# A change to a kernel

A Trainium2 kernel in Tile. Each change is traced through the code before it is run; then its result is given, and at the end why.

## The inputs

From the reference program:

~~~python
D_MODEL = 1024
BATCH = 1
SEQ = 512
DEPTH = 2
CHUNK = 64
Q_BLOCK = 128
D_MIX = D_MODEL
N_HEADS = 8
QK_NOPE = 64
QK_ROPE = 32
QK_DIM = QK_NOPE + QK_ROPE
V_DIM = 64
Q_LORA = 384
KV_LORA = 256
ATTN_W = N_HEADS * V_DIM
CONV_W = D_MIX - ATTN_W
CONV_K = 31
D_FF = 2816
ROPE_THETA = 10000.0
EPS = 1e-6
IN_COLS = Q_LORA + KV_LORA + QK_ROPE + 2 * CONV_W
kernel_name = "hymba_mla_conformer_conv_macaron"
_drawn_inputs = setup_inputs
def setup_inputs(seed: int = 0) -> dict:
    key = jax.random.key(seed)
    ks = jax.random.split(key, 24)
    L, D, F = DEPTH, D_MODEL, D_FF
    def w(k, shape, fan_in):
        return jax.random.normal(k, shape, jnp.float32) * (fan_in ** -0.5)
    def gain(k, shape):
        return 1.0 + 0.02 * jax.random.normal(k, shape, jnp.float32)
    def bias(k, shape):
        return 0.02 * jax.random.normal(k, shape, jnp.float32)
    return {
        "x": jax.random.normal(ks[0], (BATCH, SEQ, D), jnp.float32),
        "ffn1_norm": gain(ks[1], (L, D)),
        "ffn1_w_gate": w(ks[2], (L, D, F), D),
        "ffn1_w_up": w(ks[3], (L, D, F), D),
        "ffn1_w_down": w(ks[4], (L, F, D), F),
        "mix_norm": gain(ks[5], (L, D)),
        "w_in": w(ks[6], (L, D, IN_COLS), D),
        "q_latent_norm": gain(ks[7], (L, Q_LORA)),
        "w_uq": w(ks[8], (L, Q_LORA, N_HEADS * QK_DIM), Q_LORA),
        "kv_latent_norm": gain(ks[9], (L, KV_LORA)),
        "w_ukv": w(ks[10], (L, KV_LORA, N_HEADS * (QK_NOPE + V_DIM)), KV_LORA),
        "q_norm": gain(ks[11], (L, QK_DIM)),
        "k_norm": gain(ks[12], (L, QK_DIM)),
        "conv_w": w(ks[13], (L, CONV_K, CONV_W), CONV_K),
        "conv_b": bias(ks[14], (L, CONV_W)),
        "conv_ln_g": gain(ks[15], (L, CONV_W)),
        "conv_ln_b": bias(ks[16], (L, CONV_W)),
        "w_out": w(ks[17], (L, D_MIX, D), D_MIX),
        "ffn2_norm": gain(ks[18], (L, D)),
        "ffn2_w_gate": w(ks[19], (L, D, F), D),
        "ffn2_w_up": w(ks[20], (L, D, F), D),
        "ffn2_w_down": w(ks[21], (L, F, D), F),
        "post_norm": gain(ks[22], (L, D)),
    }
def setup_inputs(seed=0):
    import zlib
    import numpy as np
    out = dict(_drawn_inputs(seed))
    spreads = {}
    factors = {'ffn1_norm': 4.232,
     'mix_norm': 4.034,
     'q_latent_norm': 8.0,
     'kv_latent_norm': 8.0,
     'q_norm': 8.0,
     'k_norm': 8.0,
     'conv_ln_g': 4.113,
     'conv_ln_b': 4.689,
     'ffn2_norm': 5.259}
    for name, (base, spread) in spreads.items():
        noise = np.random.default_rng([zlib.crc32(name.encode()), seed]).standard_normal(out[name].shape)
        drawn = base * np.exp(spread * noise) if base else spread * noise
        out[name] = __import__('jax').numpy.asarray(drawn.astype(out[name].dtype))
    for name, factor in factors.items():
        out[name] = (out[name] * factor).astype(out[name].dtype)
    return out
~~~

## The kernel

This version passes the check below. Parts that the changes do not touch are left out, as marked.

~~~python
# ... lines 1 to 4 stand in the diff
from concourse._compat import with_exitstack
FP = mybir.dt.float32
FR = mybir.dt.float32r
BF = mybir.dt.bfloat16
I32 = mybir.dt.int32
AF = mybir.ActivationFunctionType
ALU = mybir.AluOpType
AX = mybir.AxisListType
P = 128
D = 1024
S = 512
L = 2
KD = D // P
NT = S // P
H = 8
DN = 64
# ... lines 21 to 28 left out
NF = F // P
EPS = 1e-6
WC = 1024
# ... lines 32 to 34 left out
HS = S // 2
RING = 35
WIDE = 6
NP = 3
NC = 3
CHUNKS = ((0, 2), (2, 5), (5, 8), (8, 11))
# ... lines 41 to 49 left out
SEQ = "q0 R c1 q1 q2 qo k kt tt uq uk c2 c3"
# ... lines 51 to 57 left out
WOG = 4
# ... lines 59 to 66 left out
APART = ("b21", "t3", "t4")
# ... lines 68 to 79 left out
def encoder_kernel(ctx: ExitStack, tc: tile.TileContext, xT, consts, vecs, rgain, wgu1, wd1, wdq1,
# ... lines 81 to 86 left out
    wpool = ctx.enter_context(tc.tile_pool(name="w", bufs=4))
# ... lines 88 to 90 left out
    def nm(s):
        uid[0] += 1
        return f"{s}{uid[0]}"
    def slot(dt=FP, w=S):
        return ring.tile([P, w], dt, tag="r", name=nm("r"))
    def tmp(w=S, dt=FP):
        return tmps.tile([P, w], dt, tag="t", name=nm("t"))
    def bank():
        return psum.tile([P, S], FP, tag="ps", name=nm("ps"))
    def behind(ins):
        stack = ExitStack()
        for i in ins:
            stack.enter_context(tc.issue_after(i))
        return stack
    def conv_bank():
        return psum.tile([P, S], FP, tag="cv", name=nm("cv"), bufs=1)
# ... lines 107 to 113 stand in the diff
    rg = cpool.tile([P, L, 2, DR], FP, name="rg")
    first_gain = cpool.tile([P, KD], FP, name="first_gain")
    A.dma_start(out=first_gain, in_=vecs[:, 0, VOFF["g1"][0]:VOFF["g1"][0] + KD])
    nc.sync.dma_start(out=x[:, 0, :], in_=xT[0])
    ident = cst[:, CID:CID + P]
    ones = cpool.tile([P, P], FP, name="ones")
    V.memset(ones, 1.0)
    A.activation(tiny("pre", 1), ones[:, 0:1], AF.Silu)
    awake = bank()
    for _ in range(WAKE):
        T.matmul(awake[:, 0:P], ones, ones, start=True, stop=True)
    minus_half = cpool.tile([P, H], FP, name="minus_half")
    V.memset(minus_half, -0.5)
    onesm = cpool.tile([P, P], FP, name="onesm")
    V.memset(onesm, 1.0 / CW)
    mrow = cpool.tile([P, P], BF, name="mrow")
# ... lines 130 to 137 left out
    def load_w(src, w, kind="", queue=None):
        raw = wpool.tile([P, WC], FP, tag="raw", name=nm("raw"), bufs=3)
        (queue or nc.sync).dma_start(out=raw[:, :w], in_=src)
        hi = part(0)
        order["cast"] = in_turn("h", lambda: A.copy(hi[:, :w], raw[:, :w]))
        lo = low()
        if kind == "sum":
            A.activation(lo[:, :w], raw[:, :w], AF.Copy, scale=-1.0)
            G.dma_start(out=lo[:, :w], in_=src, accum_op=ALU.add)
            return hi, lo
        e = G if kind in POOLW.split() else V
        in_turn(e, lambda: e.tensor_tensor(lo[:, :w], raw[:, :w], hi[:, :w].bitcast(FP), ALU.subtract))
        return hi, lo
    weights = wpool.tile([P, 2 * WN * WC + WOFF[1]], FR, name="weights", bufs=1)
    used, was = [0, 0], [False, False]
    def part(j, moved=False):
# ... lines 154 to 156 left out
        i = (j * WN + used[j] % WN) * WC + (WOFF[j] if moved else 0)
        used[j] += 1
        return weights[:, i:i + WC]
    turns = {}
    def in_turn(key, make):
        with tc.issue_after(turns[key]) if key in turns else nullcontext():
            turns[key] = make().ins
# ... lines 164 to 166 left out
    order = {}
    def ordered(name):
        return order[name]
    def mm3(o, lh, ll, rh, rl, first, last, free=False):
        T.matmul(o, lh, rh, start=first, stop=False, skip_group_check=free)
        T.matmul(o, lh, rl, start=False, stop=False, skip_group_check=free)
        order["mm"] = T.matmul(o, ll, rh, start=False, stop=last, skip_group_check=free).ins
        return order["mm"]
    def split(src, made=slot):
        hi, lo = made(FR), made(FR)
        order["high"] = A.copy(hi, src).ins
        order["evicted"] = V.tensor_tensor(lo, src, hi.bitcast(FP), ALU.subtract).ins
        return hi, lo
    def split_scaled(src, scale, w=S, p=P):
        hi, lo = slot(FR, w), slot(FR, w)
        order["split"] = A.activation(hi[:p], src, AF.Copy, scale=scale).ins
        order["scaled"] = V.scalar_tensor_tensor(lo[:p], src, scale, hi[:p].bitcast(FP), ALU.mult, ALU.subtract).ins
        return hi, lo
    def rsqrt(y, ve):
        return G.tensor_tensor(y, ve, minus_half[:, 0:y.shape[1]], ALU.pow).ins
    class Stats:
        def __init__(self):
            self.acc = self.tail = None
        def add(self, src, scale=1.0, last=False, eng=None, apart=False, into=None):
            if self.acc is None:
                self.acc = slot() if into is None else into
                A.activation(self.acc, src, AF.Square, scale=scale)
                return self.acc
            sq = tmp() if into is None else into
            A.activation(sq, src, AF.Square, scale=scale)
# ... lines 197 to 199 left out
            self.last = (eng or (V if last else G)).tensor_tensor(self.acc, self.acc, sq, ALU.add).ins
            return sq
        def add_scaled(self, sq, scale):
            if self.acc is None:
                self.acc = slot()
                V.tensor_scalar(self.acc, sq, scale, None, ALU.mult)
            else:
                self.last = V.scalar_tensor_tensor(self.acc, sq, scale, self.acc, ALU.mult, ALU.add).ins
        def sums(self, made=bank):
            ps = made()
            parts = [self.acc] + ([self.tail] if self.tail is not None else [])
            for part in parts:
                for t in range(NT):
                    order["sums"] = T.matmul(ps[:, t:t + 1], part[:, t * P:(t + 1) * P], ones[:, 0:1],
                                             start=part is self.acc and (t == 0 or len(parts) == 1),
                                             stop=part is parts[-1], skip_group_check=len(parts) > 1).ins
            return ps[:, 0:NT]
        def token(self, n, made=bank):
            self.ve = small.tile([P, NT], FP, tag="vtok", name=nm("vtok"), bufs=4)
            V.tensor_scalar(self.ve, self.sums(made), 1.0 / n, EPS, ALU.mult, ALU.add)
# ... lines 220 to 222 left out
    def spread(r, made=bank):
        ps = made()
        for t in range(NT):
            order["spread"] = T.transpose(ps[:, t * P:(t + 1) * P], r[:, t:t + 1].to_broadcast([P, P]), ident).ins
        return ps
    def spread_sb(r):
        ps = spread(r)
        R = slot()
        A.copy(R, ps)
        return R
    def group(o, w, rhs, ks, n, ts=slice(0, S), end=None):
        for k in ks:
            c = slice(k * P, (k + 1) * P)
            order["product"] = mm3(o, w[0][:, c], w[1][:, c], rhs[k][0][:, ts], rhs[k][1][:, ts], k == 0,
                                   k == (n - 1 if end is None else end))
    def groups(srcs, rhs, parts):
        ws = [load_w(src, WC) for src in srcs]
        os = [bank() for _ in srcs]
        for a, b in parts:
            for o, w in zip(os, ws):
                group(o, w, rhs, range(a, b), KD)
        return os
    def split_into(q, src, w=WC):
        hi = part(0, True)
        in_turn("h", lambda: A.copy(hi[:, :w], src[:, :w]))
        lo = low(True)
        order["lo"] = in_turn(V, lambda: V.tensor_tensor(lo[:, :w], src[:, :w], hi[:, :w].bitcast(FP), ALU.subtract))
        return hi, lo
    def ffn(l, gx, norm, wgu, wd, wdq, gain, done, w0=None, whole=True,
            late_rows=False):
        with tc.tile_pool(name="f", bufs=4) as fpool:
# ... lines 254 to 260 stand in the diff
            return fpool.tile([P, WC], FP, tag="fr", name=nm("fr"), bufs=4)
        def late():
            return wpool.tile([P, WC], FP, tag="raw", name=nm("raw"), bufs=3)
        def wide(t):
            return t.rearrange("p (j t) -> p j t", j=2)
        def quarters(w, n, first=False):
            a = quarter(), quarter() if first else late(), quarter(), quarter()
            for q in range(4):
                nc.sync.dma_start(out=a[q][:, :n], in_=w[q])
            return *a, late()
        def plain(os, ws, ks):
            for gu, o in enumerate(os):
                for k in ks if o is not None else ():
                    w = ws[k % 2]
                    c = slice(gu * 512 + k // 2 * P, gu * 512 + (k // 2 + 1) * P)
                    mm3(o, w[0][:, c], w[1][:, c], gx[k][0], gx[k][1], k == 0, k == KD - 1)
        def plain_first(os, ws):
            for k in KS:
                for gu, o in enumerate(os):
                    w = ws[k % 2]
                    c = slice(gu * 512 + k // 2 * P, gu * 512 + (k // 2 + 1) * P)
                    mm3(o, w[0][:, c], w[1][:, c], gx[k][0], gx[k][1], k == KS[0], k == KS[-1])
        def plain_out(os, R):
            t = tmp()
            V.tensor_tensor(t, os[0], R, ALU.mult)
            s = tmp()
            A.activation(s, t, AF.Silu)
            u = tmp()
            V.tensor_tensor(u, os[1], R, ALU.mult)
            V.tensor_tensor(u, u, s, ALU.mult)
            return split(u)
# ... lines 292 to 351 stand in the diff
                    for par, t in ((0, e), (1, o)):
                        m = 4 * i + 2 * j + par
                        V.scalar_tensor_tensor(t[:, j], x[:, m, :], gain[:, m:m + 1], R, ALU.mult, ALU.mult)
                        yield
                b11, b12, b21, b22 = (v[:, :, h * HS:(h + 1) * HS] for v in (e, o) for h in range(2))
                for n, src in (("b11", b11), ("b21", b21)):
                    X[n].append(halved(src, "xj" if n in APART else ""))
                    yield
                t3 = diff(b12, b22)
                yield
                t2 = diff(t3, b11)
                yield
                X["t2"].append(halved(t2))
                yield
                X["t3"].append(halved(t3, "xj"))
                yield
                t1 = diff(b11, b12)
                yield
                X["t1"].append(halved(t1))
                yield
                t4 = diff(b21, t2, ALU.add)
                yield
                X["t4"].append(halved(t4, "xj"))
                yield
                X["b22"].append(halved(b22, "xs" if i else ""))
                yield
        def product(o, w, n, start, stop):
            with tc.issue_after(order["pe"]):
                for gu in range(2):
                    for k in range(4):
                        hi, lo = X[n][k // 2]
                        t = slice(k % 2 * HS, (k % 2 + 1) * HS)
                        c = slice(gu * 512 + k * P, gu * 512 + (k + 1) * P)
                        last = mm3(o[:, gu * HS:(gu + 1) * HS], w[0][:, c], w[1][:, c], hi[:, t], lo[:, t],
                                   start and gu == 0 and k == 0, stop and k == 3, True)
            order["pe"] = last
        def copied(o, src):
            A.copy(o, src)
            return o
        def subtracted(w, src, n=WC):
            lo = fpool.tile([P, WC], FR, tag="ls", name=nm("ls"), bufs=2)
            A.activation(lo[:, :n], src[:, :n], AF.Copy, scale=-1.0)
            G.dma_start(out=lo[:, :n], in_=w, accum_op=ALU.add)
            return lo
        def summed(w, src, n=WC, lo=None):
            lo = subtracted(w, src, n) if lo is None else lo
            hi = part(0, True)
            in_turn("h", lambda: A.copy(hi[:, :n], src[:, :n]))
            return hi, lo
        def pair(p, quartered):
            a11, a12, a21, a22, s3 = quarters(wgu[l, p], WC, p == CHUNKS[0][1])
            bx, by, bz = bank(), bank(), bank()
            product(bx, split_into("a11", a11), "b11", True, True)
            a = copied(tmp(), bx)
            product(by, summed(wgu[l, p, 1], a12), "b21", True, True)
            with after("first"):
                V.tensor_tensor(s3, a11, a21, ALU.add)
                V.tensor_tensor(a21, a21, a22, ALU.add)
                V.tensor_tensor(a11, a11, a21, ALU.add)
                V.tensor_tensor(a12, a12, a11, ALU.add)
            V.tensor_tensor(a, a, by, ALU.add)
            s = tmp()
            A.activation(s[:, 0:HS], a[:, 0:HS], AF.Silu)
            V.tensor_tensor(s[:, 0:HS], s[:, 0:HS], a[:, HS:S], ALU.mult)
            product(bx, split_into("s2", a11), "t2", False, True)
            r2 = wide(fpool.tile([P, WC], FP, tag="e", name=nm("e"), bufs=1))
            copied(r2[:, 0], bx)
            product(bz, split_into("s3", s3), "t3", True, True)
            d = copied(tmp(), bz)
            product(bx, split_into("s1", a21), "t1", False, True)
            copied(r2[:, 1], bx)
            order["first"] = V.tensor_tensor(r2[:, 1], d, r2[:, 1], ALU.subtract).ins
            product(bz, summed(wgu[l, p, 3], a22), "t4", False, True)
            V.tensor_tensor(r2[:, 0], bz, r2[:, 0], ALU.subtract)
            s2 = tmp()
            s2v = s2.rearrange("p (h t) -> p h t", h=2)
            A.activation(s2v, r2[:, :, 0:HS], AF.Silu)
            V.tensor_tensor(s2v, s2v, r2[:, :, HS:S], ALU.mult)
            product(bx, split_into("s4", a12), "b22", False, True)
            A.activation(s[:, HS:S], bx[:, 0:HS], AF.Silu)
            V.tensor_tensor(s[:, HS:S], s[:, HS:S], bx[:, HS:S], ALU.mult)
            if not quartered:
                return [split(s), split(s2)]
            h0, h1 = slice(0, HS), slice(HS, S)
            b = slot(FR)
            A.copy(b[:, h0], s[:, h0])
            V.tensor_tensor(b[:, h1], s[:, h0], b[:, h0].bitcast(FP), ALU.subtract)
            b2 = split(s2)
            u, v = fpool.tile([P, S], FP, tag="u", name=nm("u"), bufs=1), tmp()
            V.tensor_tensor(u[:, h0], s[:, h1], s2[:, h1], ALU.subtract)
            order["u0"] = V.tensor_tensor(u[:, h1], u[:, h0], s[:, h0], ALU.subtract).ins
            V.tensor_tensor(v[:, h0], s[:, h0], s[:, h1], ALU.subtract)
            V.tensor_tensor(v[:, h1], s2[:, h0], u[:, h1], ALU.add)
            us = split(u)
            order["u"] = order["evicted"]
            vs = split(v)
            order["v"], order["vh"] = order["evicted"], order["high"]
# ... lines 449 to 499 stand in the diff
            V.tensor_tensor(s[:, HS:S], s[:, HS:S], bx[:, HS:S], ALU.mult)
            return out + [split(s), o2]
        def down(act, quarters_of, done=None):
            halves = isinstance(done, Finish)
            def rows_done(*ms):
                for m in ms if done and not halves else ():
                    done(m)
            np_ = len(act)
            n = 2 * np_ * P
            for g in range(2):
                a11, a12, a21, a22, s3 = quarters(quarters_of(g), n)
                px, py, pz = bank(), bank(), bank()
                def operand(src, name, q=None, lo=None):
                    return split_into(name, src, n) if q is None else summed(quarters_of(g)[q], src, n, lo)
                def products(o, w, name, start, rows=range(2)):
                    with tc.issue_after(order["pe"]):
                        for k in range(np_):
                            for i in rows:
                                c = slice((i * np_ + k) * P, (i * np_ + k + 1) * P)
                                last = mm3(o[:, i * HS:(i + 1) * HS], w[0][:, c], w[1][:, c], *act[k][name],
                                           start and k == 0 and i == 0, k == np_ - 1, True)
                    order["pe"] = last
                def times(o, src, name, start, q=None, lo=None):
                    products(o, operand(src, name, q, lo), name, start)
                def add(row, h, o, sign):
                    v = x[:, 4 * g + 2 * (1 - row):4 * g + 2 * (1 - row) + 2, h * HS:(h + 1) * HS]
                    return V.scalar_tensor_tensor(v, o.rearrange("p (m t) -> p m t", m=2), 0.5 * sign, v, ALU.mult,
                                                  ALU.add).ins
                if g and halves:
                    done.full(late(), fpool.tile([P, WC], FP, tag="e", name=nm("e"), bufs=1))
                times(px, a11, "b11", True)
                with after("u0"):
                    add(0, 0, px, 1)
                times(py, a12, "b21", True, 1)
                with after("u"):
                    add(0, 0, py, 1)
                with after("first") if g else nullcontext():
                    V.tensor_tensor(s3[:, :n], a11[:, :n], a21[:, :n], ALU.add)
                with after("first"):
                    V.tensor_tensor(a21[:, :n], a21[:, :n], a22[:, :n], ALU.add)
                    V.tensor_tensor(a11[:, :n], a11[:, :n], a21[:, :n], ALU.add)
                times(px, a11, "t2", False)
                order["second"] = add(1, 0, px, -1)
                with after("second" if g == 0 else "first"):
                    V.tensor_tensor(a12[:, :n], a12[:, :n], a11[:, :n], ALU.add)
                lo = subtracted(quarters_of(g)[3], a22, n)
                with after("u"):
                    times(pz, s3, "t3", True)
                add(1, 1, pz, 1)
                if g and halves:
                    add(1, 0, pz, 1)
                    times(py, a22, "t4", True, 3, lo)
                    add(1, 0, py, 1)
                    times(px, a21, "t1", False)
                    add(1, 1, px, -1)
                    w = operand(a12, "b22")
                    with tc.issue_after(turns[V]):
# ... lines 557 to 559 left out
                    for t in range(2):
                        with tc.issue_after(order["pe"]):
                            order["pe"] = done.turn(t, 0)
                    products(px, w, "b22", False, (0,))
                    with tc.issue_after(order["pe"]):
                        order["pe"] = done.sums(0)
                    products(px, w, "b22", False, (1,))
# ... lines 567 to 569 left out
                with after("v"), after("vh"):
                    times(px, a21, "t1", False)
                    order["first"] = add(1, 1, px, -1)
                    times(pz, a22, "t4", False, 3, lo)
                    add(1, 0, pz, 1)
                with after("v"), after("vh"):
                    times(px, a12, "b22", False)
                if g:
                    with tc.issue_after(turns[V]):
                        rows_done(*range(6))
                add(0, 1, px, 1)
            rows_done(6, 7)
        steps = None
        def scaled(os, R):
            nonlocal steps
            steps = operands(R)
# ... lines 586 to 592 stand in the diff
        for p0, p1 in CHUNKS:
            f0, fn = 2 * p0, 2 * (p1 - p0)
            last = p1 == NF // 2
            act = []
            for p in range(p0, p1):
# ... lines 598 to 604 stand in the diff
                        elif w0:
                            plain(os[r][:1], ws, range(KD))
                            plain([None] + os[r][1:], ws, range(KD // 2))
                            with tc.issue_after(order["mm"]):
                                norm()
                            with after("sums"):
                                plain([None] + os[r][1:], ws, range(KD // 2, KD))
                        elif late_rows:
                            for a, b in ((0, LS), (LS, KD)) if r else WHOLE:
                                if a == LS:
                                    with tc.issue_after(order["mm"]):
                                        norm()
# ... lines 617 to 623 stand in the diff
                                norm()
# ... lines 625 to 637 stand in the diff
                    for r in range(2):
                        ws = [load_w(wgu[l, p, 2 * r + q], WC) for q in range(2)]
                        o = [bank()]
                        if not (late_rows and not r):
                            o.append(bank())
                        if early and not r:
                            n = KD // 2 if late_rows else KD // 4
                            with tc.issue_after(order["mm"]):
                                plain(o[:1], ws, KS[:n])
                            with tc.issue_after(order["mm"]):
                                R = norm()
                            if late_rows:
                                o.append(bank())
                            with after("spread"):
                                plain(o[:1], ws, KS[n:])
                                plain([None] + o[1:], ws, range(KD))
                            scaled(os, R)
                        else:
                            plain(o, ws, range(KD))
                        advance(8)
                        act.append(plain_out(o, R))
                else:
                    order.setdefault("pe", order["mm"])
                    act += pair(p, whole or not last)
            if p0 and (whole or not last):
                c = (p0 - CHUNKS[0][1]) // NP
                down(act, lambda g: wdq[l, g, c], done if last else None)
                continue
            ahead = {}
            def block(m, queue=None):
                return load_w(wd[l, m, :, f0 * P:(f0 + fn) * P], fn * P, queue=queue)
            if p0 == 0:
                ks, ke = ((0, 1, 3), 2) if soon else (range(fn - 1), fn - 1)
                for m in range(3):
                    ahead[m] = bank(), block(m, G)
                    group(*ahead[m], act, ks, fn, end=ke)
                next_w = {3: block(3, G)}
            for m in range(KD):
# ... lines 676 to 682 left out
                if p0 == 0 and m + 4 < KD:
                    next_w[m + 4] = block(m + 4, G)
                    if m == 0:
                        order["low"] = turns[V]
                if p0 == 0:
                    advance(2)
                    if norm.after:
                        with tc.issue_after(order["evicted"]):
                            norm.after(m)
                with after("low") if m in ahead and m else nullcontext():
                    order["evicted"] = V.scalar_tensor_tensor(x[:, m, :], pd, 0.5, x[:, m, :], ALU.mult, ALU.add).ins
                if last:
                    done(m)
            if p0 == 0:
                advance(99)
    def gained(l, name, gx, g=None):
        g = vv(l, name) if g is None else g
        def f(m):
            gx.append(split_scaled(x[:, m, :], g[:, m:m + 1]))
        return f
    def mix(l, gx, norm, done):
        with tc.tile_pool(name="k", bufs=4) as kpool:
            mix_body(kpool, l, gx, norm, done)
    def mix_body(kpool, l, gx, norm, done):
        u, order, order_of = [], {}, ordered
        diag = kpool.tile([P, PT, Q], FP, tag="m", name=nm("m"), bufs=11)
        G.tensor_tensor(diag, cst[:, None, CI32:CI32 + Q].to_broadcast([P, PT, Q]),
                        vv(l, "cp")[:, :, None].to_broadcast([P, PT, Q]), ALU.mult)
        shifted = []
        def kept(dt=FP):
            return kpool.tile([P, S], dt, tag="m", name=nm("m"), bufs=11)
        ys = [kpool.tile([P, S], FP, tag=f"y{c}", name=nm("y"), bufs=1) if n else None for c, n in enumerate(TAPS)]
        def glu(pa, pg):
            tg = tmp()
            V.tensor_tensor(tg, pg, R, ALU.mult)
            sg = tmp()
            order["gate"] = A.activation(sg, tg, AF.Sigmoid).ins
            ta = tmp()
            V.tensor_tensor(ta, pa, R, ALU.mult)
            uc = kept()
            (G if GLUP else V).tensor_tensor(uc, ta, sg, ALU.mult)
            u.append(uc)
        def conv_in(c):
            pp = []
            for j in range(2):
                ps = bank()
                group(ps, load_w(wcv[l, 2 * c + j], WC, f"c{c}"), gx, range(KD), KD)
# ... lines 730 to 733 left out
            for i in range(4):
                v = slot()
                V.memset(v[:, 0:4], 0.0)
                for r in range(4):
                    nc.sync.dma_start(out=v[r * Q:(r + 1) * Q, r:], in_=u[c][i * Q:(i + 1) * Q, 0:S - r])
                shifted.append(v)
        def conv_pe():
            ps = bank()
            for a in range(PT // 4):
                for i in range(4):
                    T.matmul(ps[i * Q:(i + 1) * Q, 4 * a:], diag[:, 4 * a + i], shifted[i][:, 0:S - 4 * a],
# ... lines 745 to 751 left out
        ckl = [slot().rearrange("p (t c) -> p t c", t=2) for _ in range(NT // 2)]
# ... lines 753 to 758 left out
        def latent_q(j):
            nonlocal rm
            ps = bank()
            w = load_w(wql[l, j], WC, "q")
            if not j:
                turns[V] = summed
                group(ps, w, gx, range(QS), KD)
                with tc.issue_after(order_of("product")):
                    rm = norm()
            with tc.issue_after(order_of("sums")) if not j else nullcontext():
# ... lines 769 to 774 left out
        def latent_k():
            pk = [bank() for _ in range(NT)]
            for k0 in range(0, KD, 3):
                n = min(3, KD - k0)
                wh, wl = load_w(wkl[l, :, k0 * KW:(k0 + n) * KW], n * KW, "k")
# ... lines 780 to 785 left out
            for t in range(NT):
                A.copy(ckl[t // 2][:, t % 2], pk[t][:, :KVL])
                A.copy(cke[:, t], pk[t][:, KVL:KW])
                j = tmp()
                A.activation(j[:, :KVL], pk[t][:, :KVL], AF.Square, accum_out=ssl[:, t:t + 1])
                j = tmp()
                A.activation(j[:, :DR], pk[t][:, KVL:KW], AF.Square, accum_out=sspe[:, t:t + 1])
        tabs = []
        for side in range(2):
            tb = small.tile([P, 4, NT, 16], FP, tag=f"tab{side}", name=nm("tab"), bufs=1)
            for i, (o, h) in enumerate(((CCOS, 0), (CSIN, 1), (CSIN, 0), (CCOS, 1))):
                G.tensor_tensor(tb[:, i], cst[:, o:o + 64].rearrange("p (t j) -> p t j", t=NT),
# ... lines 798 to 800 left out
        def rope(v, tb, h):
# ... lines 802 to 805 left out
            s1, s2 = tmp(), tmp()
            for i, src in enumerate((x1, x2, x1, x2)):
                a = (s1, s2)[i // 2][:, i % 2 * w:(i % 2 + 1) * w]
                a = a.rearrange("p (t h j) -> p t h j", t=nt, h=h)
                V.tensor_tensor(a, src, tb[:, i, :, None, :].to_broadcast([P, nt, h, 16]), ALU.mult)
                m.append(a)
            V.tensor_tensor(x1, m[0], m[1], ALU.subtract)
            V.tensor_tensor(x2, m[2], m[3], ALU.add)
        def turn_latent_k():
            for j in range(2):
                ps = bank()
                for t in range(NT):
                    T.transpose(ps[:, t * P:(t + 1) * P], ckl[t // 2][:, t % 2, j * P:(j + 1) * P], ident)
# ... lines 819 to 885 left out
        rm, summed = None, norm.st.last
        for step in SEQ.split():
            if step == "R":
                R = norm()
# ... lines 890 to 895 left out
        at = []
# ... lines 897 to 950 left out
                (A.copy if eng == "A" else V.tensor_copy)(sb[:, 0:o], ps[:, 0:o])
# ... lines 952 to 1025 left out
        steps = [(m, k) for m in range(WOG) for k in range(3)] + [(m, 3) for m in range(WOG)]
# ... lines 1027 to 1062 left out
        for m0 in range(0, KD, WOG):
            ms = range(m0, min(m0 + WOG, KD))
            os = [bank() for _ in ms] if m0 else early
# ... lines 1066 to 1073 left out
    class Finish:
        def __init__(self, gp):
            self.gp, self.r = gp, []
            self.xg = {(m, h): x[:, m, h * HS:(h + 1) * HS] for m in range(KD) for h in range(2)}
            self.out = [[None, None] for _ in range(NT)]
# ... lines 1079 to 1104 left out
        def summed(self, ss, src, first, last):
            for n in range(2):
                for t in range(2):
                    i = T.matmul(ss[:, t:t + 1], src[n][:, t * P:(t + 1) * P], ones[:, 0:1],
                                 start=first and n == 0 and t == 0, stop=last and n == 1, skip_group_check=True)
            return i.ins
# ... lines 1111 to 1131 left out
        def __call__(self):
            opool = ctx.enter_context(tc.tile_pool(name="o", bufs=NT))
            last = order["pe"]
            for step in FINISH.split():
                with tc.issue_after(last):
                    if step[0] in "ab":
                        last = self.sums(int(step[1]), step[0])
                    else:
                        last = self.turn(int(step[0]), int(step[1]))
# ... lines 1141 to 1158 left out
    w0 = [(wpool.tile([P, WC], FP, tag="raw", name=nm("raw"), bufs=3), part(0), part(1)) for _ in range(2)]
    def half_w(q, gu):
        raw, hi, lo = (v[:, gu * 512:(gu + 1) * 512] for v in w0[q])
# ... lines 1162 to 1171 left out
    for o, src in ((vec, vecs), (cst, consts), (rg, rgain)):
        nc.sync.dma_start(out=o, in_=src)
    w0 = [w[1:] for w in w0]
# ... lines 1175 to 1191 left out
    class Norm:
        def __init__(self, st):
            self.st, self.r, self.after = st, None, None
# ... lines 1195 to 1200 left out
    for l in range(L):
# ... lines 1202 to 1211 left out
        if l + 1 < L:
# ... lines 1213 to 1226 left out
            class NormPost(Norm):
                def __call__(self):
# ... lines 1229 to 1239 left out
                    R = spread_sb(self.r)
# ... lines 1241 to 1251 left out
def kernel(**inputs):
# ... lines 1253 to 1317 left out
    args = [nc.dram_tensor(k, v.shape, mybir.dt.from_np(v.dtype), kind="ExternalInput").ap()
            for k, v in arrays.items()]
    args.append(nc.dram_tensor("out_x", (S, D), FP, kind="ExternalOutput").ap())
# ... lines 1321 to 1324 left out
~~~

## The check

Each version is built for the chip and then run in the instruction-level simulator with its race detector on. The run must end, and the outputs must be finite and agree with the reference within bounds. A version can fail by a data race, a semaphore race, a deadlock, NaN or inf, wrong values, a read of memory that it has not written, or a refusal by the build. The simulator fills memory that was never written with NaN and refuses most reads of bytes that still belong to an earlier tile. Tile gives a tile its slot at its first write; tiles of one tag take their slots in the order in which the code first writes them, while other ready work may be reordered; a deadlock over slots is found when the kernel is built. The race detector takes semaphore waits and drains, with what follows from them, as order. Queue order serves between TensorE's matmuls and transposes, except in the row-tile case below; on another engine it does not order a compute instruction's write after an earlier compute instruction's read, whatever the distance. It also counts as data races, when nothing orders them, two engines on one PSUM bank and 32-partition quadrant, reads included; two matmuls from different row tiles of one tiling mode into one bank and quadrant; and two Pool instructions in which different Q7 cores both read or both write the same 16 partitions, the cores being counted from each operand's start partition. A wait on an engine's compute instruction covers its earlier compute instructions. Most reads of SBUF or PSUM bytes last written under another tensor's name are refused, padding included.

## Change 1, to the kernel above

~~~diff
--- before.py
+++ after.py
@@ -1,4 +1,4 @@
-from contextlib import ExitStack, nullcontext
+from contextlib import ExitStack, contextmanager, nullcontext
 import concourse.bass as bass
 import concourse.tile as tile
 from concourse import mybir
@@ -107,7 +107,26 @@
     def tiny(tag, w, dt=FP):
         return small.tile([P, w], dt, tag=tag, name=nm(tag))
     small.tile([P, GAP], FP, tag="gap", name="gap", bufs=1)
-    V, A, G, T = nc.vector, nc.scalar, nc.gpsimd, nc.tensor
+    A, G, T = nc.scalar, nc.gpsimd, nc.tensor
+    class InOrder:
+        def __init__(self, engine):
+            self.engine, self.on, self.last = engine, False, None
+        def __getattr__(self, name):
+            f = getattr(self.engine, name)
+            if not self.on:
+                return f
+            def call(*args, **kwargs):
+                with tc.issue_after(self.last) if self.last is not None else nullcontext():
+                    made = f(*args, **kwargs)
+                self.last = made.ins
+                return made
+            return call
+        @contextmanager
+        def order(self, last=None):
+            self.on, self.last = True, last
+            yield
+            self.on = False
+    V = InOrder(nc.vector)
     x = cpool.tile([P, KD, S], FP, name="x")
     cst = cpool.tile([P, CN], FP, name="cst")
     vec = cpool.tile([P, L, VN], FP, name="vec")
@@ -254,7 +273,7 @@
             ffn_body(fpool, l, gx, norm, wgu, wd, wdq, gain, done, w0, whole, late_rows)
     def ffn_body(fpool, l, gx, norm, wgu, wd, wdq, gain, done, w0, whole, late_rows):
         fpool.tile([P, 2, S], FR, tag="xj", name=nm("xj"), bufs=WIDE)
-        fpool.tile([P, S], FR, tag="xs", name=nm("xs"), bufs=2)
+        fpool.tile([P, 2, S], FR, tag="xs", name=nm("xs"), bufs=1)
         fpool.tile([P, 48], FP, tag="gap", name=nm("gap"), bufs=1)
         fpool.tile([P, WC], FR, tag="ls", name=nm("ls"), bufs=2)
         def quarter():
@@ -292,60 +311,21 @@
         def after(name):
             return tc.issue_after(order[name]) if name in order else nullcontext()
         X = {n: [] for n in ("b11", "b21", "b22", "t1", "t2", "t3", "t4")}
+        def halved(src, where=""):
+            if where:
+                both = fpool.tile([P, 2, S], FR, tag=where, name=nm(where), bufs=WIDE if where == "xj" else 1)
+                hi, lo = both[:, 0], both[:, 1]
+            else:
+                hi, lo = slot(FR), slot(FR)
+            h3, l3 = (v.rearrange("p (j t) -> p j t", j=2) for v in (hi, lo))
+            A.copy(h3, src)
+            V.tensor_tensor(l3, src, h3.bitcast(FP), ALU.subtract)
+            return hi, lo
+        def diff(a, b, op=ALU.subtract, made=tmp):
+            t = made().rearrange("p (j t) -> p j t", j=2)
+            V.tensor_tensor(t, a, b, op)
+            return t
         def operands(R):
-            def halved(src, where=""):
-                if where == "xj":
-                    both = fpool.tile([P, 2, S], FR, tag="xj", name=nm("xj"), bufs=WIDE)
-                    hi, lo = both[:, 0], both[:, 1]
-                else:
-                    hi, lo = (fpool.tile([P, S], FR, tag="xs", name=nm("xs"), bufs=2) if where else slot(FR)
-                              for _ in range(2))
-                h3, l3 = (v.rearrange("p (j t) -> p j t", j=2) for v in (hi, lo))
-                A.copy(h3, src)
-                V.tensor_tensor(l3, src, h3.bitcast(FP), ALU.subtract)
-                return hi, lo
-            def diff(a, b, op=ALU.subtract, made=tmp):
-                t = made().rearrange("p (j t) -> p j t", j=2)
-                V.tensor_tensor(t, a, b, op)
-                return t
-            if soon:
-                eo = [(wide(quarter()), wide(quarter())) for _ in range(2)]
-                for i, (e, o) in enumerate(eo):
-                    for j in range(2):
-                        for par, t in ((0, e), (1, o)):
-                            m = 4 * i + 2 * j + par
-                            V.scalar_tensor_tensor(t[:, j], x[:, m, :], gain[:, m:m + 1], R, ALU.mult, ALU.mult)
-                            yield
-                b11, b12, b21, b22 = ([t[v][:, :, h * HS:(h + 1) * HS] for t in eo] for v in range(2) for h in range(2))
-                for n, b in (("b11", b11), ("b21", b21)):
-                    for i in range(2):
-                        X[n].append(halved(b[i], "xj" if n in APART else ""))
-                        yield
-                t3, t2 = [], []
-                for i in range(2):
-                    t3.append(diff(b12[i], b22[i], made=slot))
-                    yield
-                    X["t3"].append(halved(t3[i], "xj"))
-                    yield
-                for i in range(2):
-                    t2.append(diff(t3[i], b11[i], made=slot))
-                    yield
-                    X["t2"].append(halved(t2[i]))
-                    yield
-                for i in range(2):
-                    t1 = diff(b11[i], b12[i])
-                    yield
-                    X["t1"].append(halved(t1))
-                    yield
-                for i in range(2):
-                    t4 = diff(b21[i], t2[i], ALU.add)
-                    yield
-                    X["t4"].append(halved(t4, "xj"))
-                    yield
-                for i in range(2):
-                    X["b22"].append(halved(b22[i], "xs" if i else ""))
-                    yield
-                return
             for i in range(2):
                 e, o = wide(quarter()), wide(quarter())
                 for j in range(2):
@@ -449,51 +429,70 @@
             return [{"b11": (b[:, h0], b[:, h1]), "b21": [w[:, h0] for w in b2], "b22": [w[:, h1] for w in b2],
                      "t3": [w[:, h0] for w in us], "t2": [w[:, h1] for w in us],
                      "t1": [w[:, h0] for w in vs], "t4": [w[:, h1] for w in vs]}]
-        def second(p, os, R):
-            a11, a12, a21 = late(), late(), late()
+        def second_weights(p):
+            a11, a21, a12 = late(), late(), late()
             a22 = fpool.tile([P, WC], FP, tag="e", name=nm("e"), bufs=1)
-            for q, a in enumerate((a11, a12, a21, a22)):
+            s3 = fpool.tile([P, WC], FP, tag="xs", name=nm("xs"), bufs=1)
+            for q, a in ((0, a11), (2, a21), (3, a22), (1, a12)):
                 nc.sync.dma_start(out=a, in_=wgu[l, p, q])
+            V.tensor_tensor(s3, a11, a21, ALU.add)
+            V.tensor_tensor(a21, a21, a22, ALU.add)
+            return a11, a12, a21, a22, s3, subtracted(wgu[l, p, 0], a11), subtracted(wgu[l, p, 1], a12)
+        def second(p, os, R, ws):
+            a11, a12, a21, a22, s3, l11, l12 = ws
             bx, by, bz = bank(), bank(), bank()
             order["pe"] = order["mm"]
-            advance(10)
-            w11 = split_into("a11", a11)
-            advance(2)
+            e, o = ([wide(quarter()) for _ in range(2)] for _ in range(2))
+            for i in range(2):
+                for j in range(2):
+                    for par, t in ((0, e[i]), (1, o[i])):
+                        m = 4 * i + 2 * j + par
+                        V.scalar_tensor_tensor(t[:, j], x[:, m, :], gain[:, m:m + 1], R, ALU.mult, ALU.mult)
+            b11, b12, b21, b22 = ([t[:, :, h * HS:(h + 1) * HS] for t in v] for v in (e, o) for h in range(2))
+            X["b11"] = [halved(b) for b in b11]
+            product(bx, summed(wgu[l, p, 0], a11, WC, l11), "b11", True, True)
+            a = copied(slot(), bx)
+            X["b21"] = [halved(b, "xj") for b in b21]
+            product(by, summed(wgu[l, p, 1], a12, WC, l12), "b21", True, True)
+            t3 = []
+            for i in range(2):
+                t3.append(diff(b12[i], b22[i], made=slot))
+                X["t3"].append(halved(t3[i], "xj"))
             out = [plain_out(os[0], R)]
-            w12 = summed(wgu[l, p, 1], a12)
-            product(bx, w11, "b11", True, True)
-            a = copied(slot(), bx)
-            product(by, w12, "b21", True, True)
-            advance(4)
+            t2 = []
+            for i in range(2):
+                t2.append(diff(t3[i], b11[i], made=slot))
+                X["t2"].append(halved(t2[i]))
+            product(bz, split_into("s3", s3), "t3", True, True)
+            d = copied(slot(), bz)
             V.tensor_tensor(a11, a11, a21, ALU.add)
-            product(bz, split_into("s3", a11), "t3", True, True)
-            d = copied(slot(), bz)
-            advance(4)
-            V.tensor_tensor(a11, a11, a22, ALU.add)
             product(bx, split_into("s2", a11), "t2", False, True)
             r0, r1 = slot(), slot()
             copied(r0, bx)
-            V.tensor_tensor(a21, a21, a22, ALU.add)
+            for i in range(2):
+                X["t1"].append(halved(diff(b11[i], b12[i])))
+            product(bx, split_into("s1", a21), "t1", False, True)
+            copied(r1, bx)
+            lo = subtracted(wgu[l, p, 3], a22)
+            for i in range(2):
+                X["t4"].append(halved(diff(b21[i], t2[i], ALU.add), "xj"))
+            product(bz, summed(wgu[l, p, 3], a22, WC, lo), "t4", False, True)
+            V.tensor_tensor(a12, a12, a11, ALU.add)
+            w = split_into("s4", a12)
+            for i in range(2):
+                X["b22"].append(halved(b22[i], "xs" if i else ""))
+            product(bx, w, "b22", False, True)
             V.tensor_tensor(a, a, by, ALU.add)
             s, s2 = slot(), slot()
             A.activation(s[:, 0:HS], a[:, 0:HS], AF.Silu)
-            advance(4)
-            product(bx, split_into("s1", a21), "t1", False, True)
+            out.append(plain_out(os[1], R))
             V.tensor_tensor(s[:, 0:HS], s[:, 0:HS], a[:, HS:S], ALU.mult)
-            copied(r1, bx)
             V.tensor_tensor(r1, d, r1, ALU.subtract)
-            lo = subtracted(wgu[l, p, 3], a22)
-            advance(4)
-            product(bz, summed(wgu[l, p, 3], a22, WC, lo), "t4", False, True)
-            V.tensor_tensor(a12, a12, a11, ALU.add)
-            w = split_into("s4", a12)
-            advance(2)
-            product(bx, w, "b22", False, True)
-            out.append(plain_out(os[1], R))
             V.tensor_tensor(r0, bz, r0, ALU.subtract)
             for h, r in enumerate((r0, r1)):
+                A.activation(s2[:, h * HS:(h + 1) * HS], r[:, 0:HS], AF.Silu)
+            for h, r in enumerate((r0, r1)):
                 c = slice(h * HS, (h + 1) * HS)
-                A.activation(s2[:, c], r[:, 0:HS], AF.Silu)
                 V.tensor_tensor(s2[:, c], s2[:, c], r[:, HS:S], ALU.mult)
             o2 = split(s2)
             A.activation(s[:, HS:S], bx[:, 0:HS], AF.Silu)
@@ -586,7 +585,7 @@
             for o in os:
                 act.append(plain_out(o, R))
         def advance(n):
-            for _ in range(n):
+            for _ in range(n if steps else 0):
                 next(steps, None)
         early = w0 or late_rows
         soon = not early
@@ -598,7 +597,8 @@
                 if p == 0:
                     os = []
                     for r in range(2):
-                        ws = w0[2 * r:2 * r + 2] if w0 else [load_w(wgu[l, p, 2 * r + q], WC) for q in range(2)]
+                        if not (soon and r):
+                            ws = w0[2 * r:2 * r + 2] if w0 else [load_w(wgu[l, p, 2 * r + q], WC) for q in range(2)]
                         os.append([bank(), bank()])
                         if w0 and not r:
                             plain_first(os[r], ws)
@@ -617,7 +617,7 @@
                                 with after("sums") if a == LS else nullcontext():
                                     plain(os[r], ws, range(a, b))
                         elif r:
-                            plain(os[r], ws, range(KD))
+                            plain(os[r], ws1, range(KD))
                         else:
                             plain(os[r][:1], ws, range(KD - 1))
                             with tc.issue_after(order["mm"]):
@@ -625,13 +625,15 @@
                             with after("sums"):
                                 plain(os[r][:1], ws, range(KD - 1, KD))
                                 plain([None] + os[r][1:], ws, range(3))
+                            ws1 = [load_w(wgu[l, p, 2 + q], WC) for q in range(2)]
+                            w2 = second_weights(p + 1)
                             with tc.issue_after(order["mm"]):
                                 R = norm()
                             with after("spread"):
                                 plain([None] + os[r][1:], ws, range(3, KD))
-                            steps = operands(R)
                 elif p < CHUNKS[0][1] and soon:
-                    act += second(p, os, R)
+                    with V.order():
+                        act += second(p, os, R, w2)
                 elif p < CHUNKS[0][1]:
                     if late_rows:
                         turns[V] = norm.last
~~~

### Trace

1. The hunks in order.
- The import gains `contextmanager`.
- `V` becomes an `InOrder` wrapper around `nc.vector`; when switched on, it chains every Vector instruction behind the previous one.
- Tag "xs" goes from two `[P, S]` FR slots to one `[P, 2, S]` slot.
- `halved` and `diff` move out of `operands`, and the `soon` branch of `operands` goes.
- `second_weights` is new: tags "raw" (three tiles), "e", "xs", "ls" (two), and the DMAs of `wgu[l, p, 0..3]`.
- `second` builds the X operands itself, between its products on `bx`, `by`, `bz`.
- `advance` is guarded by `steps`.
- `ws1` and `w2` are made before the second `norm()`, and `second` runs under `V.order()`.

2. The wrapper. `__getattr__` runs only for missing names, so `V.tensor_tensor` reaches the engine. `turns[V]` needs a hashable object, and a plain class instance is one; `(eng or V)` is truthy. `call` returns `made`, so `in_turn`'s `make().ins` still works. The class method `order` does not shadow the dict `order`, because class names are not visible in the functions. Inside `second` the Vector methods used are `scalar_tensor_tensor` and `tensor_tensor`, both of whose results already had `.ins` taken in this code. The names hold.

3. Could the chain lose a data wait? `plain_out` writes `u` from `os[1]` and at once computes `u * s` in place, both on Vector. The Trainium skill's VectorE page says the DRAIN does not make a same-engine read after a write safe, so a real wait is needed. `issue_after` adds a NoSync edge beside the access history, from which Tile generates the semaphores; nothing printed removes that dependency.

4. Could the chain close a cycle? Every edge goes from an instruction traced earlier to one traced later. Slot waits are the only way back, so the tags below are counted in code order.

5. Tag "raw", 3 slots. `ws` takes two tiles and `ws1` two, each last read inside its `load_w`. Then `a11`, `a21`, `a12` take three. No "raw" tile is first written until `block(0, G)`, after `second` has ended; the last read of a raw tile is `split_into("s4", a12)`. Three live, three slots.

6. Ring of `weights`. Now `ws` and `ws1` are live together: four parts per side, because `plain([None] + os[r][1:], ws, range(3, KD))` still reads `ws` after `ws1` is loaded. Is `WN` at least 4? Its definition is left out. The block loop makes `ahead[0]`, `ahead[1]`, `ahead[2]` with a product left open on each (`ks` omits `ke`), then `next_w = {3: block(3, G)}`: four weights alive at once in the version that passes. So four fit. The moved parts of `second` begin after `plain(os[1], ws1, range(KD))` in code order, and overlaps belong to one tile, so they are tracked.

7. Tag "ls", 2 slots: `l11`, `l12`, then `lo` for quarter 3. Both earlier tiles are last read by products "b11" and "b21", which precede `subtracted(wgu[l, p, 3], a22)`. Tag "e", 1 slot: `a22` is last read in `summed(..., a22, WC, lo)`; the next user is `r2` in `pair`. Both close.

8. Tag "xs", 1 slot of 4096 bytes. `s3` is `[P, WC]` FP, 4096 bytes, last read by `split_into("s3", s3)`. `halved(b22[1], "xs")` comes later and stays for the pairs. The old two slots of 2048 bytes sum to the same 4096, so SBUF does not grow.

9. "fr" and "xj". `e` and `o` take four "fr" tiles, and the tag has four; the next `quarter()` is in `pair`. "xj" holds b21, t3, t4 twice, six, equal to `WIDE`. The two halves of each are written by A (hi) and V (lo) before any product reads them.

10. Ring "r", 35. `gx`'s 16 are last read by `plain(os[1], ws1, ...)`, before `second`. At the end X holds b11, t2, t1 at four each and b22 at two, 14. Add `R`, `a`, `d`, `r0`, `r1`, `s`, `s2`, two `plain_out` pairs, `o2` and `split(s)`: 14 + 7 + 8 = 29. Midway `t3` and `t2` add four at most, before the later ones exist. It fits.

11. PSUM. At the start of `second`, `os` holds four banks; products on `bx` and `by` now precede `plain_out(os[0], R)`, so six are live. Then two free and `bz` makes five. The pool's bank count is left out, but in the early path `os` holds four, `o[0]` one and the spread of `norm()` one, which is six in passing code. During the moved `norm()` only `os[0]`'s two are held. No slot deadlock shows.

12. Accumulation. `bx`: "b11" starts; `a` is copied out; "t2" adds, `r0`; "t1" adds, `r1`; "b22" adds. `bz`: "t3" starts, `d`; "t4" adds, and `r0 = bz - r0`. That is the sequence of the old code on each bank. The skill's PSUM page says `first_mm` clears bits over the whole bank; `start` falls only on gu 0, k 0 of "b11", "b21" and "t3", each in its own bank, so no open group is cut.

13. Weight sums. `s3 = a11 + a21`, then `a21 = a21 + a22` (s1), then `a11 = a11 + a21`, which is a11 + a21 + a22 (s2), and `a12 = a12 + a11` (s4). The old sums agree up to rounding. Is a raw quarter overwritten before its split? `l11` and the high copy of `a11` both precede `a11`'s update, `l12` and the copy of `a12` precede `a12`'s, and `a22` is never changed. `subtracted` negates the rounded source and the Pool DMA adds the DRAM quarter, with Tile ordering that DMA after the A write on the same tile.

14. Operands. `b11, b12` come from `e` at h 0 and 1, `b21, b22` from `o`: as in the removed block. t3 = b12 - b22, t2 = t3 - b11, t1 = b11 - b12, t4 = b21 + t2 match too. `s2` takes Silu for both halves and then both multiplies, on disjoint column halves.

15. Control paths. With `soon`, `ws1` and `w2` are set at r 0 before r 1 and p 1 read them. With `early`, `not (soon and r)` stays true, and `scaled` still sets `steps`. When `soon`, `steps` stays None and `advance(2)`, `advance(99)` do nothing; X is already full.

16. Weighing: no step reached a fault. The riskiest new access is the early `ws1` load beside live `ws`, closed by the four simultaneous weights of the block loop; next is the six-bank peak, closed by the early path. Unseen definitions of `low`, `part` and `norm` leave some doubt. The forecast is that the version passes.

Verdict before the run: it passes the check (chance of passing: 81 in 100).

### Result

The version passed the check.

## Why change 1 passed

A near version deadlocked:

~~~text
DeadlockException: Deadlock detected!
Tile raw868_6096 (needed by I-6097, InstDMACopy from kernel.py::159) is waiting for a slot of tag 'raw' of pool 'w' (bufs=3); all of that tag's slots are held by raw859_6057, raw860_6058, raw861_6059.
Tile ls910_6365 (needed by I-6366, InstActivation from kernel.py::373) is waiting for a slot of tag 'ls' of pool 'f' (bufs=2); all of that tag's slots are held by ls864_6068, ls865_6071.
Tile fr945_6613 (needed by I-6617, InstDMACopy from kernel.py::288) is waiting for a slot of tag 'fr' of pool 'f' (bufs=4); all of that tag's slots are held by fr875_6157, fr876_6158, fr877_6159, fr878_6160.
[cut]
~~~

From that version to this one:

~~~diff
--- before.py
+++ after.py
@@ -598,5 +598,6 @@
                     os = []
                     for r in range(2):
-                        ws = w0[2 * r:2 * r + 2] if w0 else [load_w(wgu[l, p, 2 * r + q], WC) for q in range(2)]
+                        if not (soon and r):
+                            ws = w0[2 * r:2 * r + 2] if w0 else [load_w(wgu[l, p, 2 * r + q], WC) for q in range(2)]
                         os.append([bank(), bank()])
                         if w0 and not r:
@@ -617,5 +618,5 @@
                                     plain(os[r], ws, range(a, b))
                         elif r:
-                            plain(os[r], ws, range(KD))
+                            plain(os[r], ws1, range(KD))
                         else:
                             plain(os[r][:1], ws, range(KD - 1))
@@ -625,4 +626,5 @@
                                 plain(os[r][:1], ws, range(KD - 1, KD))
                                 plain([None] + os[r][1:], ws, range(3))
+                            ws1 = [load_w(wgu[l, p, 2 + q], WC) for q in range(2)]
                             w2 = second_weights(p + 1)
                             with tc.issue_after(order["mm"]):
~~~

The place most easily broken is tag "raw", with `bufs=3`. `second_weights` fills all three slots with `a11`, `a21` and `a12`, which stay live into `second`: `a12` is last read by `split_into("s4", a12)`. Any "raw" tile first written between must wait for them.

In the near version row 1's `load_w` came after `second_weights`. The message shows it: `raw868_6096` needs a slot held by `raw859_6057`, `raw860_6058` and `raw861_6059`. Those are likely `a11`, `a21` and `a12`, since three consecutive numbers fit the three `late()` calls.

They could not be released. The copies of `a11` and `a12` in `summed` go through `in_turn("h", ...)`, behind the cast of the waiting `load_w`, and `product` is issued after `order["mm"]`, row 1's matmuls, which need that weight. The "ls" line (`lo` behind likely `l11` and `l12`) and the "fr" line follow from the same stop.

Here `ws1 = [load_w(wgu[l, p, 2 + q], WC) for q in range(2)]` stands before `w2 = second_weights(p + 1)`. Its raw tiles are read only inside `load_w`, so they free without `second`. The `if not (soon and r):` guard stops row 1 loading again. The rule is the message's slot wait with the settled order of first writes.

On a chip. No chip run of this version is shown, and a pass in the simulator leaves that open.

The trace in hindsight. No step's argument is false here; step 11's phrase "the moved `norm()`" is wrong, since the diff leaves that call in place and puts the loads before it. Step 5 decided it: "No "raw" tile is first written until `block(0, G)`, after `second` has ended", and three live tiles meet three slots. The near run confirms that this count is the critical one, although step 16 named the weights ring and the six-bank peak as the riskiest places instead. Step 6 inferred `WN` from the block loop, step 11 inferred the bank count from the early path, and step 10 took `R` as one ring slot through a left-out `norm`; the pass settles that these suffice in the simulator. The definition of `low` was also left out, and that of `part` in part.

To carry over. When a weight prefetch that fills every slot of a tag is moved earlier, check that no tile of that tag is first written between the prefetch and its last reads, and that those reads do not queue behind such a tile's consumers.
